# A change to a kernel

A Trainium2 kernel in raw Bass. Each change is traced through the code before it is run; then its result is given, and at the end why.

## The inputs

From the reference program:

~~~python
D_MODEL = 1024
BATCH = 1
SEQ = 256
DEPTH = 1
RET_HEADS = 4
RET_HEAD_DIM = D_MODEL // 2 // RET_HEADS
RET_WIDTH = RET_HEADS * RET_HEAD_DIM
RET_CHUNK = 128
DN_HEADS = 4
DN_HEAD_DIM = D_MODEL // 2 // DN_HEADS
DN_WIDTH = DN_HEADS * DN_HEAD_DIM
DN_CHUNK = 64
CONV_WIDTH = 4
ROPE_THETA = 10000.0
N_GROUPS = 4
EXPERTS_PER_GROUP = 8
N_EXPERTS = N_GROUPS * EXPERTS_PER_GROUP
TOP_K = 2
D_EXPERT = D_MODEL // 2
N_MOD = 6
NORM_EPS = 1e-6
IN_COLS = 4 * RET_WIDTH + 4 * DN_WIDTH + 2 * DN_HEADS
N_MIXERS = 4
EPS = 1e-6
POOL_WINDOWS = (2, 4, 8, 16)
POOL_GROUP = D_MODEL // len(POOL_WINDOWS)
S5_GROUP = 16
S5_GROUPS = D_MODEL // S5_GROUP
S5_STATE = 64
S5_DT_MIN = 1e-3
S5_DT_MAX = 1e-1
LRU_WIDTH = D_MODEL
LRU_BLOCKS = 4
LRU_BLOCK = LRU_WIDTH // LRU_BLOCKS
LRU_CONV = 4
LRU_C = 8.0
SB_HEADS = 16
SB_HEAD_DIM = D_MODEL // SB_HEADS
SB_Q_BLOCK = 128
FFN_HIDDEN = 2816
FFN_CONV = 3
_drawn_inputs = setup_inputs
def setup_inputs(seed=0):
    out = dict(first_inputs(seed))
    for name, value in second_inputs(seed + 1).items():
        if name != "x":
            out[name + "_2"] = value
    return out
def setup_inputs(seed=0):
    import zlib
    import numpy as np
    out = dict(_drawn_inputs(seed))
    spreads = {}
    factors = {'norm1_w': 3.449,
     'dn_norm_w': 4.595,
     'norm2_w': 3.37,
     'b_group': 23.52,
     'b_expert': 4.678,
     'final_norm_w': 102.77,
     'norm_mix_g_2': 74.585,
     'norm_ffn_g_2': 17.694,
     'pool_b_2': 123.33,
     'ffn_conv_b_2': 34.54}
    for name, (base, spread) in spreads.items():
        noise = np.random.default_rng([zlib.crc32(name.encode()), seed]).standard_normal(out[name].shape)
        drawn = base * np.exp(spread * noise) if base else spread * noise
        out[name] = __import__('jax').numpy.asarray(drawn.astype(out[name].dtype))
    for name, factor in factors.items():
        out[name] = (out[name] * factor).astype(out[name].dtype)
    return out
~~~

## The kernel

This version passes the check below. Parts that the changes do not touch are left out, as marked.

~~~python
from contextlib import ExitStack
import numpy as np
import concourse.bass as bass
from concourse import mybir
ALU = mybir.AluOpType
ACT = mybir.ActivationFunctionType
AX = mybir.AxisListType.X
F32 = mybir.dt.float32
F32R = mybir.dt.float32r
I32 = mybir.dt.int32
U32 = mybir.dt.uint32
R = 4
SLOTS = 64
NBLK = 256 // SLOTS
NE = 32
SPARE = 9999.0
# ... lines 17 to 22 stand in the diff
        self.sem, self.n, self.at = sem, 0, {}
    def up(self, *name):
        self.n += 1
        if name:
            self.at[name] = self.n
        return self.sem, 1
    def now(self):
        return self.sem, self.n
    def of(self, *name):
        return self.sem, self.at[name]
class Banks:
    def __init__(self):
        self.turn, self.count, self.kept, self.at = 0, [0] * 8, set(), {}
# ... lines 36 to 40 left out
    def take(self, name, keep):
        while self.turn % 8 in self.kept:
            self.turn += 1
        b = self.turn % 8
        self.turn += 1
        self.count[b] += 1
        self.at[name] = (b, self.count[b])
        if keep:
            self.kept.add(b)
        return b, self.count[b]
class Slots:
    def __init__(self):
        self.count, self.at, self.before, self.inside = {}, {}, {}, {}
    def place(self, name, s, transfers=1):
        self.count[s] = self.count.get(s, 0) + transfers
        self.before[name] = self.inside.get(s)
        self.inside[s] = name
        self.at[name] = (s, self.count[s])
class Route:
    def __init__(self, sem, p, jobs, done, bank_free, banks):
        self.p, self.jobs = p, jobs
        self.mm = done
        self.high_rows, self.low_rows, self.spread_ready = (sem(p + n) for n in ("high_rows", "low_rows", "spread_ready"))
        self.picked, self.silu_done = sem(p + "picked"), sem(p + "silu_done")
        self.bank_free, self.banks = bank_free, banks
    def drained(self, *name):
        b, k = self.banks.at[name]
        return self.bank_free[b], k
def weights_after(i):
    if i == NE - 2:
        return (NE - 1,)
    return (i + 2,) if i + 2 < NE - 1 else ()
# ... lines 73 to 85 left out
        same = (p[:, None] // (2 * b)) == (p[None, :] // (2 * b))
# ... lines 87 to 103 left out
def late_constants():
# ... lines 105 to 107 left out
    for w in WINDOWS:
# ... lines 109 to 111 left out
        own = np.where((u - (s + 128) >= 0) & (u - (s + 128) < w), 1.0 / w, 0.0) - (u == s + 128)
# ... lines 113 to 115 left out
    at, out = 0, {}
# ... lines 117 to 120 left out
def program(nc, I, out):
    where, n_const = layout()
    ctx = ExitStack()
    with ctx:
        def sb(name, shape, dt=F32):
            return ctx.enter_context(nc.sbuf_tensor(name, shape, dt))
        def sem(name):
            return ctx.enter_context(nc.semaphore(name))
        C = sb("consts", [128, 258])
        with ExitStack() as room_v:
            vrow = room_v.enter_context(nc.sbuf_tensor("vrow", [128, 1024], F32))
        vrow_r = sb("vrow_r", [128, 1024], F32R)
        with ExitStack() as room_w:
            ring = room_w.enter_context(nc.sbuf_tensor("ring", [128, R, 4096], F32))
        ring_r = sb("ring_r", [128, R, 4096], F32R)
        X = sb("X", [128, 2, 1024])
        with ExitStack() as room_g:
            gates = room_g.enter_context(nc.sbuf_tensor("gates", [128, 2, 1024], F32))
        gates_r = sb("gates_r", [128, 2, 1024], F32R)
# ... lines 140 to 146 stand in the diff
        room_a = ctx.enter_context(ExitStack())
        def sa(name, shape):
            return room_a.enter_context(nc.sbuf_tensor(name, shape, F32))
        arena = sa("arena", [128, 3, 4096])
        proj = sa("proj", [128, 5, 2, 512])
        with ExitStack() as room_q:
            RQ = room_q.enter_context(nc.sbuf_tensor("RQ", [128, 8, 256], F32))
        RQr = room_a.enter_context(nc.sbuf_tensor("RQ_r", [128, 8, 256], F32R))
        with ExitStack() as room_h:
            hT = room_h.enter_context(nc.sbuf_tensor("hT", [128, 8, 256], F32))
        hTr = room_a.enter_context(nc.sbuf_tensor("hT_r", [128, 8, 256], F32R))
        CB = sa("consts2", [128, n_const - 258])
        part_ = sa("part", [128, 2, 512])
        stacks = sa("stacks", [128, 3, 128])
        WR = sa("WR", [128, 8, 36])
        room_a.close()
        AH, AL = (sb(k, [128, 22, 256], F32R) for k in ("act_h", "act_l"))
        WH, WL = (sb(k, [128, 2, 2048], F32R) for k in ("w_h", "w_l"))
        HH, HL = (sb(k, [128, 8, 256], F32R) for k in ("h_h", "h_l"))
        held = nc.dram_tensor("held", (128, 1024), F32, kind="Internal").ap()
        held_r = nc.dram_tensor("held_r", (128, 1280), F32, kind="Internal").ap()
        PS = [ctx.enter_context(nc.psum_tensor(f"ps{i}", [128, 512], F32)) for i in range(8)]
        def cst(name):
            a, n = where[name]
            return C[:, a:a + n] if a < 258 else CB[:, a - 258:a - 258 + n]
        s_at = [0]
# ... lines 173 to 179 stand in the diff
            n = int(np.prod(shape))
            a = w_at[0]
            w_at[0] += n
            assert w_at[0] <= 1024
# ... lines 184 to 199 left out
        def tok(n):
            return slice(n * 128, (n + 1) * 128)
        ident, incl, strict, ones = cst("ident"), cst("incl"), cst("strict"), cst("ones")
        eps, sel, half = cst("eps"), cst("sel"), cst("nhalf")
# ... lines 204 to 222 left out
        first_at = where["incl"][0] - 258
        w2_first = [CB[:, first_at:first_at + 1024], CB[:, first_at + 1024:first_at + 2048], gates[:, 1, :],
                    hT[:, 0:4, :].rearrange("p a b -> p (a b)")]
# ... lines 226 to 231 stand in the diff
        ss, rr = small(16), small(16)
        tms = [[small(8) for _ in range(3)] for _ in range(2)]
        cols, ccol = small(56), small(8)
        crep = small(256).rearrange("p (a b) -> p a b", a=8)
        modc = small(32).rearrange("p (a c) -> p a c", a=4)
        ab = small(16).rearrange("p (n h) -> p n h", n=2)
        z, az, gl, beta, ea, GC, EG, BE = (small(8).rearrange("p (n h) -> p n h", n=2) for _ in range(8))
        eal = small(4)
        angles_at = s_at[0]
        ang, kk_, cs, sn = (small(128).rearrange("p (n f) -> p n f", n=2) for _ in range(4))
        posf = small(2)
        room = small(1024)
        rt = [room[:, 256 * i:256 * i + 256].rearrange("p (h f) -> p h f", h=4) for i in range(4)]
        OR = [room[:, 512 * n:512 * n + 512].rearrange("p (h d) -> p h d", h=4) for n in range(2)]
        ab_turned = room[:, 0:256]
        AB = room[:, 256:512].rearrange("p (c n) -> p c n", c=8)
        KT = small(512).rearrange("p (h d) -> p h d", h=4)
        seg_slot = (0, 1, None, 2, 3, None)
        heads4 = "p (h d) -> p h d"
        def tap(q, c):
            return cols[:, 12 * q + c:12 * q + c + 1]
        def mixed(n, side):
# ... lines 254 to 259 stand in the diff
        L = ws(2, 36)
        lg = L[:, :, 0:4]
        gm, ohg, sc_g, m2_g = ws(2, 1), ws(2, 4), ws(2, 4), ws(2, 1)
# ... lines 263 to 265 left out
        ohg4 = ohg.unsqueeze(3).to_broadcast([128, 2, 4, 8])
        M = [ws(2, 4, 8), ws(2, 4, 8)]
        flat = [m.rearrange("p n g e -> p n (g e)") for m in M]
# ... lines 269 to 274 stand in the diff
        rows = hT[:, 5, :]
        XR = flat_p[:, 0:2048].rearrange("p (n d) -> p n d", n=2)
        XT2 = flat_p[:, 2048:3072].rearrange("p (e c s) -> p e c s", e=2, c=8)
# ... lines 278 to 294 stand in the diff
        pair_m = [small(2) for _ in range(2)]
        third = small(4).rearrange("p (n g) -> p n g", n=2)
        TH = MX[:, :, :].rearrange("p n (a t) -> p (n a) t", t=256)
        w_f = I["ffn_w_in_2"][0].rearrange("(c p) (a n) -> p c a n", p=128, a=2)
        w_o = I["ffn_w_out_2"][0].rearrange("(c p) n -> p c n", p=128)
# ... lines 300 to 304 left out
        mm, vd, ad, gd = (Tally(sem(n)) for n in ("matmuls_done", "vector_done", "scalar_done", "gpsimd_done"))
        bank_free = [sem(f"bank_free{b}") for b in range(8)]
        banks = Banks()
        slots = [ring[:, i, :] for i in range(R)] + [arena[:, i, :] for i in range(3)]
        slot_full = [sem(f"slot_full{s}") for s in range(R + 3)]
        half_full = [sem(f"half_full{s}") for s in range(R + 3)]
# ... lines 311 to 319 left out
        parts = [(kind, i, half) for kind, i in (("proj", 2), ("proj", 0), ("proj", 1), ("proj", 3), ("proj", 4))
                 for half in range(2)] + [("wo", j, half) for half in range(2) for j in range(2)]
        def part_views(s):
            kind, i, half = parts[s]
            slot, cs = units.at[kind, i][0], slice(2048 * half, 2048 * half + 2048)
            high = ring_r[:, HIGH, 2048 * (s % 2):2048 * (s % 2) + 2048]
# ... lines 326 to 332 stand in the diff
        for i, name in enumerate(moe_order):
            units.place(name, (2, 4, 5, 6, 0, 1, 3)[i % 7])
# ... lines 335 to 341 stand in the diff
        def filled(name):
            s, k = units.at[name]
            return slot_full[s], 16 * k
# ... lines 345 to 347 left out
        def drained(*name):
            b, k = banks.at[name]
            return bank_free[b], k
        (const_in, stacks_in, mods_in, consts2_in, x_in, early_in, small_in, gains_in,
         stored) = (sem(n) for n in ("const_in", "stacks_in", "mods_in", "consts2_in", "x_in", "early_in", "small_in",
                                     "gains_in", "stored"))
        ada_half = sem("ada_half")
        crep_ready, rows_ready, qk_ready, vn_ready, dn_rows, x1_ready = (
            sem(n) for n in ("crep_ready", "rows_ready", "qk_ready", "vn_ready", "dn_rows", "x1_ready"))
        chosen, places_ready, ffn_rows, split_ready, act_ready = (
            sem(n) for n in ("chosen", "places_ready", "ffn_rows", "split_ready", "act_ready"))
        silu_c, qkv_act, qk_squared, softplus_step, qk_exp, exp_decay, head_sq = (
            sem(n) for n in ("silu_c", "qkv_act", "qk_squared", "softplus_step", "qk_exp", "exp_decay", "head_sq"))
        gate_exp, second_sq, mix_rows, w_high, tap_ready, act_high = (
            sem(n) for n in ("gate_exp", "second_sq", "mix_rows", "w_high", "tap_ready", "act_high"))
        pow_ready, gate_rows, decay_ready, masked_ready, rotated, ret_rows, z_weighted, angles = (
            sem(n) for n in ("pow_ready", "gate_rows", "decay_ready", "masked_ready", "rotated", "ret_rows",
                             "z_weighted", "angles"))
        ab_zeroed, chunk_ready_a, chunk_ready_v = sem("ab_zeroed"), sem("chunk_ready_a"), sem("chunk_ready_v")
        rows_made, gated, router_scaled, h2_rows = (sem(n) for n in ("rows_made", "gated", "router_scaled", "h2_rows"))
        gains_zeroed, gains_high, gains_low = (sem(n) for n in ("gains_zeroed", "gains_high", "gains_low"))
        overflow_known, shares_ready = sem("overflow_known"), sem("shares_ready")
        split_high, split_low, rows_high, rows_low, mixed_high, gate2_in = (
            sem(n) for n in ("split_high", "split_low", "rows_high", "rows_low", "mixed_high", "gate2_in"))
        first_sq, third_sq, weighted_half, pool_scaled = (sem(n) for n in ("first_sq", "third_sq", "weighted_half", "pool_scaled"))
        main = Route(sem, "", [(e, 0) for e in range(NE)], mm, bank_free, banks)
        more = Route(sem, "more_", [(e, blk) for e in range(NE) for blk in range(1, NBLK)],
                     Tally(sem("more_matmuls_done")), [sem(f"more_bank_free{b}") for b in range(8)], Banks())
        more_full, more_used = [sem(f"more_full{i}") for i in range(3)], {}
        more_vd = Tally(sem("more_vector_done"))
        spilled, restored = sem("spilled"), sem("restored")
        more_places_ready, more_shares_ready = sem("more_places_ready"), sem("more_shares_ready")
        def tensor_program(pe):
            def take(*name, keep=False):
                b, k = banks.take(name, keep)
                if k > 1:
                    pe.wait_ge(bank_free[b], k - 1)
                return PS[b]
            def turn_over(n):
                b = banks.next()
                if banks.count[b]:
                    pe.wait_ge(bank_free[b], banks.count[b])
                for _ in range(n):
                    pe.matmul(PS[b][:, 0:256], ident, C[:, 0:256], start=True, stop=True)
# ... lines 392 to 401 left out
            def four_chunks(ps, s, n, kind, first=False, final=False):
                half = parts[s][2]
                _, high, low = part_views(s)
# ... lines 405 to 409 left out
            def ada(j, half=None):
                w = unit(("ada", j), 512)
                ps = take("ada", j)
                if half:
                    pe.wait_ge(half, 16)
# ... lines 415 to 458 left out
            second = column_total(1, 0)
# ... lines 460 to 513 left out
            def project(s):
                _, seg, half = parts[s]
# ... lines 516 to 660 left out
            def w_out(n, j, g):
                s = parts.index(("wo", j, g))
                pe.wait_ge(mixed_high, 2 * g + n + 1)
                pe.wait_ge(split_high, s + 1)
                four_chunks(wo[n, j], s, n, 0, first=(g == 0))
                pe.wait_ge(split_low, s + 1)
                four_chunks(wo[n, j], s, n, 1)
                pe.wait_ge(*drained("m_turned", n, g))
                i = four_chunks(wo[n, j], s, n, 2, final=(g == 1))
                if g:
                    i.then_inc(*mm.up("wo", n, j))
                elif n:
                    i.then_inc(*mm.up("part", s))
# ... lines 674 to 681 left out
            for i in range(2):
                pe.wait_ge(*drained("ada", 10 + i))
                t = pe.matmul(ps[64 * i:64 * i + 64, :], sel[:, 0:64], late_part[i], start=True, stop=True)
            t.then_inc(*mm.up("gate2"))
            w_out(0, 0, 1)
            w_out(0, 1, 1)
            turn_mixed(1, 1)
            def turn_x1(n):
# ... lines 690 to 723 stand in the diff
            pe.matmul(ps[:, 32:64], ones, SM[:, 0, :], start=True, stop=False)
            pe.matmul(ps[:, 32:64], strict, SM[:, 1, :], start=False, stop=True).then_inc(*mm.up("rank"))
            ps = take("sizes")
# ... lines 727 to 749 left out
            def aside(i):
                if i == 3:
                    ps = take("fcol")
                    pe.transpose(ps[:, 0:96], stacks[0:96, 1, :], ident[0:96, 0:96])
                    pe.transpose(ps[:, 96:192], stacks[0:96, 2, :], ident[0:96, 0:96]).then_inc(*mm.up("fcol"))
# ... lines 755 to 760 left out
            def past_first():
                for b in range(8):
                    if b not in banks.kept:
                        pe.wait_ge(bank_free[b], banks.count[b])
# ... lines 765 to 768 left out
                for b in range(8):
                    if more.banks.count[b]:
                        pe.wait_ge(more.bank_free[b], more.banks.count[b])
# ... lines 772 to 780 left out
            counts = mm.n, banks.turn, list(banks.count), set(banks.kept)
            with pe.If(some < 1):
                second_half()
            mm.n, banks.turn, banks.count, banks.kept = counts
            with pe.Else():
                past_first()
                second_half()
        def expert_weights(E, kind, i):
# ... lines 789 to 794 stand in the diff
            full = (more_full[s], 16 * (i + 1))
            return ring[:, s, :].rearrange("p (a b) -> p a b", b=1024 if kind == "w2" else 512), full, full
        def tensor_experts(pe, E, acc, low, high, aside, before_first, behind_first):
            end = NE if E is main else high
            def take(*name, keep=False):
                b, k = E.banks.take(name, keep)
                if k > 1:
                    pe.wait_ge(E.bank_free[b], k - 1)
                return PS[b]
# ... lines 804 to 815 left out
            def up(i):
                u1, half1, full1 = expert_weights(E, "w1", i)
                u3, half3, full3 = expert_weights(E, "w3", i)
                ps = take("up", i)
                for k in range(8):
                    if k % 4 == 0:
                        pe.wait_ge(*E.drained("pick", i // 2, k // 4))
                        pe.wait_ge(*(half1 if k == 0 else full1))
                    pe.matmul(ps[0:SLOTS, :], XTe[i % 2][:, k, :], u1[:, k, :], start=(k == 0), stop=(k == 7))
                    if k % 4 == 0:
                        pe.wait_ge(*(half3 if k == 0 else full3))
                    t = pe.matmul(ps[64:64 + SLOTS, :], XTe[i % 2][:, k, :], u3[:, k, :], start=(k == 0), stop=(k == 7))
                    if k == 3:
                        t.then_inc(*E.mm.up("up_half", i))
                t.then_inc(*E.mm.up("up", i))
            def turn_h(i):
                ps = take("turn_h", i)
                src = HD[i % 2].rearrange("s (p c) -> s c p", c=4)
                pe.wait_ge(*E.drained("up", i))
                for c in range(4):
                    t = pe.transpose(ps[:, c * SLOTS:(c + 1) * SLOTS], src[:, c, :], ident[0:SLOTS, 0:SLOTS])
                t.then_inc(*E.mm.up("turn_h", i))
            def down(i):
                u2, half2, full2 = expert_weights(E, "w2", i)
                ps = take("down", i)
                pe.wait_ge(*E.drained("turn_h", i))
# ... lines 842 to 848 stand in the diff
                    if k == 1:
                        t.then_inc(*E.mm.up("down_half", i))
                t.then_inc(*E.mm.up("down", i))
            def combine(i):
                pe.wait_ge(E.spread_ready, i + 1)
                if E is main and i == NE - 1:
# ... lines 855 to 861 left out
            def combine_last(i):
                pe.wait_ge(*E.drained("down", i))
                for n in range(2):
                    for j in range(2):
                        own = slice(64 * j, 64 * j + 64)
# ... lines 867 to 894 left out
        def tensor_last(pe, take, turn_over):
# ... lines 896 to 970 left out
            acc = [take("out", a) for a in range(4)]
# ... lines 972 to 987 left out
        def vector_program(ve):
            pow_at = [0]
            def full(*name):
                ve.wait_ge(*mm.of(*name))
                return PS[banks.at[name][0]]
            def free(*name):
                return bank_free[banks.at[name][0]], 1
# ... lines 995 to 1019 left out
                ve.tensor_tensor(modc[:, s4, :], ps[:, :, 0], b_mod[:, seg, :], ALU.add).then_inc(*free("columns", seg))
# ... lines 1021 to 1105 left out
                ve.tensor_tensor(AT[:, n], v4(ps), BT[:, n], ALU.mult).then_inc(*free("at", n))
# ... lines 1107 to 1163 left out
            ve.tensor_tensor(UK, v4(ps), DEC[:, 0, :, 127:128].to_broadcast([128, 4, 128]), ALU.mult).then_inc(*free("u0"))
# ... lines 1165 to 1182 left out
            def mixed_low(n, g):
                ps = full("m_turned", n, g)
                ve.wait_ge(mixed_high, 2 * g + n + 1)
                ve.tensor_tensor(hTr[:, 4 * g:4 * g + 4, tok(n)], ps[:, :].rearrange("p (c t) -> p c t", c=4),
                                 row_high[g][:, :, tok(n)].bitcast(F32), ALU.subtract).then_inc(*free("m_turned", n, g))
# ... lines 1188 to 1200 left out
            ve.wait_ge(*drained("columns", 4))
# ... lines 1202 to 1204 left out
            ve.tensor_tensor(WRS, WR[:, :, :], modc[:, 3, :].unsqueeze(2).to_broadcast([128, 8, 36]), ALU.mult).then_inc(router_scaled, 1)
            ve.wait_ge(gate2_in, 32)
            ve.tensor_tensor(g2x, full("gate2")[:, :], bias2, ALU.add).then_inc(*free("gate2"))
            def residual(n, j):
                ps = full("wo", n, j)
                ve.wait_ge(*vd.now())
                ve.tensor_tensor(part_[:, j, :], ps[:, :], gates[:, 0, 512 * j:512 * j + 512], ALU.mult).then_inc(*free("wo", n, j))
                ve.wait_ge(*drained("wo", n, j))
                ve.tensor_tensor(X[:, n, 512 * j:512 * j + 512], X[:, n, 512 * j:512 * j + 512], part_[:, j, :],
                                 ALU.add).then_inc(*(x1_ready, 1) if j else vd.up())
# ... lines 1215 to 1220 stand in the diff
            residual(1, 0)
            copy_x1(0)
            newton(rr[:, 0:1], [q[:, 0:1] for q in tms[0]])
            vd.at["rr0",] = vd.n
# ... lines 1225 to 1232 stand in the diff
                ve.scalar_tensor_tensor(L[:, n, :], full("logits", n)[:, 0:36], rr[:, n:n + 1], rb, ALU.mult, ALU.add).then_inc(*free("logits", n))
            ve.wait_ge(*drained("logits", 0))
            ve.wait_ge(*drained("logits", 1))
            e_all = L[:, :, 4:36].rearrange("p n (g e) -> p n g e", g=4)
            rev_all = cst("rev8").unsqueeze(1).unsqueeze(1).to_broadcast([128, 2, 4, 8])
            def by_group(m):
                return m.unsqueeze(3).to_broadcast([128, 2, 4, 8])
            def before_last():
                ve.wait_ge(vd.sem, vd.n - 1)
# ... lines 1242 to 1307 left out
            def shares():
                ve.wait_ge(*mm.of("shares", 0, 3))
                ve.tensor_copy(of_block(gate_of, 0), PS[banks.at["shares", 0][0]][:, 0:NE]).then_inc(*free("shares", 0))
# ... lines 1311 to 1385 left out
        def vector_experts(ve, E, end, aside, places, gate_values, behind_first, middle):
            def full(*name):
                ve.wait_ge(*E.mm.of(*name))
                return PS[E.banks.at[name][0]]
            def free(*name):
                return E.bank_free[E.banks.at[name][0]], 1
            def up(i):
                ps = full("up", i)
                ve.wait_ge(E.silu_done, i + 1)
                if i > 1:
                    ve.wait_ge(*E.mm.of("turn_h", i - 2))
                ve.tensor_tensor(HD[i % 2], SL[i % 2], ps[64:64 + SLOTS, :], ALU.mult).then_inc(*free("up", i))
            def turn_h(i):
                ps = full("turn_h", i)
                if i > 1:
                    ve.wait_ge(*E.mm.of("down", i - 2))
                ve.tensor_copy(HTe[i % 2], ps[:, 0:4 * SLOTS].rearrange("p (c s) -> p c s", c=4)).then_inc(*free("turn_h", i))
            def gated_rows(i):
# ... lines 1404 to 1411 left out
                ve.scalar_tensor_tensor(YG, ps[:, :], gate_of[:, col:col + 1], g2x, ALU.mult, ALU.mult).then_inc(*free("down", i))
            def low_part(i):
                for j in range(2):
                    own, other = slice(64 * j, 64 * j + 64), slice(64 - 64 * j, 128 - 64 * j)
# ... lines 1416 to 1424 left out
            up(0)
            for i in range(end):
                before_last = E is main and i == NE - 2
# ... lines 1428 to 1436 stand in the diff
                    behind_first()
                gated_rows(i)
                if not (E is main and i in (NE - 3, NE - 1)):
# ... lines 1440 to 1566 left out
        def scalar_program(ac):
            def full(*name):
                ac.wait_ge(*mm.of(*name))
                return PS[banks.at[name][0]]
            def free(*name):
                return bank_free[banks.at[name][0]], 1
# ... lines 1573 to 1586 left out
            def ada(j):
# ... lines 1588 to 1595 left out
                if j in (6, 7, 8, 9):
                    half = slice(64 * (j % 2), 64 * (j % 2) + 64)
# ... lines 1598 to 1612 left out
            def higher(s):
                kind, i, _ = parts[s]
                src, high, _ = part_views(s)
# ... lines 1616 to 1663 left out
            def turn_rotated(seg):
                for n in range(2):
                    ps = full("rq", seg, n)
                    ac.copy(RQ[:, 4 * seg:4 * seg + 4, tok(n)], v4(ps)).then_inc(*free("rq", seg, n))
# ... lines 1668 to 1682 left out
            ac.copy(KT, v4(full("kt"))).then_inc(*free("kt"))
# ... lines 1684 to 1714 left out
            def turn_mixed(n, g):
                ps = full("m_turned", n, g)
                ac.copy(row_high[g][:, :, tok(n)], ps[:, :].rearrange("p (c t) -> p c t", c=4)).then_inc(mixed_high, 1)
# ... lines 1718 to 1739 left out
            def turned(n):
                ps = full("x1_turned", n, 0)
                ac.copy(hT[:, 0:4, tok(n)], ps[:, :].rearrange("p (c t) -> p c t", c=4)).then_inc(*free("x1_turned", n, 0))
            def normed_rows(n):
                ac.activation(XR[:, n, :].rearrange("t (c p) -> t c p", c=8), X[:, n, :].rearrange("t (p c) -> t c p", c=8),
                              ACT.Copy, scale=rr[:, n:n + 1]).then_inc(h2_rows, 1)
# ... lines 1746 to 1759 stand in the diff
            ac.activation(eg, eg, ACT.Exp).then_inc(gate_exp, 1)
# ... lines 1761 to 1766 stand in the diff
                    ac.copy(gain_parts[0:4, :], gain_in).then_inc(gains_high, 1)
# ... lines 1768 to 1775 stand in the diff
                some = ac.value_load(flag_i[0:1, 0:1], min_val=0, max_val=1)
                with ac.If(some > 0):
                    ac.wait_ge(spilled, 64)
# ... lines 1779 to 1781 left out
            scalar_experts(ac, main, NE, aside, middle)
# ... lines 1783 to 1792 left out
        def scalar_experts(ac, E, end, aside, middle):
            def up(i):
                ac.wait_ge(*E.mm.of("up", i))
                ps = PS[E.banks.at["up", i][0]]
                if i > 1:
                    ac.wait_ge(*E.drained("up", i - 2))
                ac.activation(SL[i % 2], ps[0:SLOTS, :], ACT.Silu).then_inc(E.silu_done, 1)
            def high(i):
                if i > 1:
                    ac.wait_ge(*E.mm.of("combine", i - 2))
                ac.wait_ge(*E.drained("down", i))
                for j in range(2):
                    own = slice(64 * j, 64 * j + 64)
                    ac.copy(YB[i % 2][own, j, :], YG[own, :]).then_inc(E.high_rows, 1)
# ... lines 1807 to 1823 left out
        def scalar_last(ac, full, free, row_squares):
# ... lines 1825 to 1852 left out
            for c in range(1, 8, 2):
                ac.activation(hT[:, c, :], full("mix", c)[:, 0:256], ACT.Copy, scale=fcol[:, 176 + c:177 + c]).then_inc(*free("mix", c))
# ... lines 1855 to 1860 left out
            for n in range(2):
                for g in range(2):
                    ps = full("f_turned", n, g)
                    ac.copy(HH[:, 4 * g:4 * g + 4, tok(n)], ps[:, :].rearrange("p (c t) -> p c t", c=4)).then_inc(act_high, 1)
# ... lines 1865 to 1897 left out
        def gpsimd_program(po):
            def power(scale, eps_val, src, tmp):
                m, y, _ = tmp
                po.tensor_scalar(m, src, scale, eps_val, ALU.mult, ALU.add).then_inc(*gd.up())
                po.wait_ge(*gd.now())
                po.tensor_tensor(y, m, half.to_broadcast([128, src.shape[1]]), ALU.pow).then_inc(pow_ready, 1)
            def row_power(*name, n):
                po.wait_ge(*ad.of(*name))
                power(1.0 / 1024, 1e-6, ss[:, n:n + 1], [q[:, 0:1] for q in tms[n]])
            def head_power(turn, n):
                po.wait_ge(*vd.of("head_sum", turn))
                power(1.0 / 128, 1e-6, ss[:, 4 * n + 4:4 * n + 8], [q[:, 4:8] for q in tms[n]])
            po.memset(AB, 0.0).then_inc(ab_zeroed, 1)
            po.wait_ge(const_in, 16)
            for n in range(2):
                row_power("x_sq", n, n=n)
            po.wait_ge(*vd.of("gates"))
            for n in range(2):
                po.tensor_copy(GR[:, n], heads_bc(gl[:, n, :])).then_inc(gate_rows, 1)
                po.tensor_copy(BR[:, n], heads_bc(beta[:, n, :])).then_inc(gate_rows, 1)
            po.wait_ge(*mm.of("dn", 2, 3))
            for g in range(2):
                po.wait_ge(rows_high, g + 1)
                po.tensor_tensor(hTr[:, 4 * g:4 * g + 4, :], hT[:, 4 * g:4 * g + 4, :], row_high[g].bitcast(F32),
# ... lines 1922 to 1934 left out
            def rotate(seg, n):
# ... lines 1936 to 1943 left out
                for q, (xa, tr) in enumerate(((x1, cb), (x2, sb_), (x2, cb), (x1, sb_))):
                    po.tensor_tensor(rt[q], xa, tr, ALU.mult).then_inc(*gd.up())
                po.wait_ge(*gd.now())
# ... lines 1947 to 1963 left out
            po.tensor_copy(posf, posi[:, :]).then_inc(*gd.up())
            po.wait_ge(consts2_in, 16)
            po.wait_ge(*gd.now())
            for n in range(2):
                po.tensor_scalar(ang[:, n, :], cst("freq"), posf[:, n:n + 1], None, ALU.mult).then_inc(*gd.up())
            po.wait_ge(*gd.now())
            po.tensor_scalar(kk_, ang, float(1 / (2 * np.pi)), None, ALU.mult).then_inc(*gd.up())
            po.wait_ge(*gd.now())
            po.tensor_scalar(kk_, kk_, MAGIC, None, ALU.add).then_inc(*gd.up())
            po.wait_ge(*gd.now())
            po.tensor_scalar(kk_, kk_, -MAGIC, None, ALU.add).then_inc(*gd.up())
            for cc in (C1, C2, C3):
                po.wait_ge(*gd.now())
                po.tensor_scalar(cs, kk_, -cc, None, ALU.mult).then_inc(*gd.up())
                po.wait_ge(*gd.now())
                po.tensor_tensor(ang, ang, cs, ALU.add).then_inc(*gd.up())
            po.wait_ge(*gd.now())
# ... lines 1981 to 1998 left out
            row_power("x1_sq", 0, n=0)
            row_power("x1_sq", 1, n=1)
            po.wait_ge(*mm.of("logits", 1))
# ... lines 2002 to 2007 stand in the diff
                             ident[64:128, 96:100].unsqueeze(2).to_broadcast([64, 4, 128]), ALU.add).then_inc(gains_zeroed, 1)
            gpsimd_last(po)
        def gpsimd_last(po):
            def root(y, m):
                po.tensor_tensor(y, m, half.to_broadcast([128, m.shape[1]]), ALU.pow).then_inc(pow_ready, 1)
# ... lines 2013 to 2023 left out
        def sync_program(sp):
            def used(name):
                if name == ("high",):
                    return mm.of("wo", 1, 1)
                kind, i = name
# ... lines 2029 to 2037 left out
            def used_half(name):
                kind = name[0]
# ... lines 2040 to 2042 left out
            def load(name, src):
                s, _ = units.at[name]
# ... lines 2045 to 2053 left out
            w_out = I["w_out"][0, :, :].rearrange("(c p) n -> p c n", p=128)
# ... lines 2055 to 2062 left out
            s, _ = units.at["ada", 3]
# ... lines 2064 to 2071 left out
            sp.dma_start(alog, I["a_log"][0, :].partition_broadcast(128)).then_inc(early_in, 16)
            sp.dma_start(dtb, I["dt_bias"][0, :].partition_broadcast(128)).then_inc(early_in, 16)
            sp.dma_start(CB[:, :], I["consts"][:, 258:n_const]).then_inc(consts2_in, 16)
# ... lines 2075 to 2101 left out
            for i in range(2):
                sp.dma_start(bias2[64 * i:64 * i + 64, :],
                             I["b_ada"][0, 5120 + 512 * i:5632 + 512 * i].partition_broadcast(64)).then_inc(gate2_in, 16)
# ... lines 2105 to 2110 left out
            sp.dma_start(CB[:, first_at:first_at + 2048].rearrange("p (a b) -> p a b", b=1024), w2_src[:, 0:2, :]).then_inc(first_a, 16)
# ... lines 2112 to 2115 left out
            def load_halves(*names):
                for half in range(2):
                    for name in names:
                        s, _ = units.at[name]
                        src = expert(*name)
                        a, inner = src.shape[1] // 2, src.shape[2]
                        dst = slots[s].rearrange("p (a b) -> p a b", b=inner)
                        old = units.before[name]
                        if old is None or old[0] == "dn":
                            sp.wait_ge(*mm.of("o1"))
                            sp.wait_ge(ret_rows, 2)
                        else:
                            sp.wait_ge(*(used(old) if half else used_half(old)))
                        if half:
                            sp.dma_start(dst[:, a:, :], src[:, a:, :]).then_inc(slot_full[s], 16)
                        else:
                            sp.dma_start(dst[:, 0:a, :], src[:, 0:a, :]).then_inc(half_full[s], 16)
            load_halves(("w1", 0))
            load_halves(("w3", 0))
            load_halves(("w1", 1), ("w3", 1))
            def load_rest(i):
                if i:
                    load_halves(("w2", i))
# ... lines 2139 to 2151 stand in the diff
            sp.wait_ge(*mm.of("down_half", FIRST[0]))
            sp.dma_start(CB[:, first_at:first_at + 2048].rearrange("p (a b) -> p a b", b=1024), w2_src[:, 0:2, :]).then_inc(first_a, 16)
            sp.wait_ge(*mm.of("down", FIRST[0]))
            for k in (2, 3):
                sp.dma_start(w2_first[k], w2_src[:, k, :]).then_inc(first_b, 16)
            for i in range(3, MIDDLE - 1):
                load_rest(i)
            load_halves(("w2", MIDDLE - 1))
            sp.wait_ge(overflow_known, 1)
            some = sp.value_load(flag_i[0:1, 0:1], min_val=0, max_val=1)
            with sp.If(some > 0):
                sp.wait_ge(*mm.of("down", MIDDLE - 1))
                N = len(more.jobs)
                sp.wait_ge(main.spread_ready, MIDDLE)
                sp.wait_ge(main.low_rows, 2 * MIDDLE)
                sp.wait_ge(*main.drained("up", MIDDLE))
                for g in range(2):
                    sp.wait_ge(*main.drained("pick", MIDDLE // 2, g))
# ... lines 2170 to 2175 left out
                def load_more(s, i):
                    kind = ("w1", "w3", "w2")[s]
                    src = expert(kind, more.jobs[i][0])
                    if i:
                        sp.wait_ge(*more.mm.of("down" if kind == "w2" else "up", i - 1))
# ... lines 2181 to 2198 left out
            s, _ = units.at["mixer",]
            sp.wait_ge(*used(units.before["mixer",]))
            sp.dma_start(slots[s][:, 0:1536], I["late"]).then_inc(slot_full[s], 16)
            sp.dma_start(slots[s][:, 2048:4096].rearrange("p (a b) -> p a b", b=256),
                         I["pool_w_2"][0].rearrange("g (c p) d -> p (g c) d", p=128)).then_inc(slot_full[s], 16)
# ... lines 2204 to 2212 left out
            for u in range(11):
                s, _ = units.at["fin", u]
# ... lines 2215 to 2218 left out
            for u in range(6):
                nk = min(4, 22 - 4 * u)
                s, _ = units.at["fout", u]
# ... lines 2222 to 2226 left out
        def ffn_part(h):
            s, _ = units.at[ffn_unit(h)]
# ... lines 2229 to 2236 left out
        def _(eng):
            tensor_program(eng)
        @block.vector
        def _(eng):
            vector_program(eng)
        @block.scalar
        def _(eng):
            scalar_program(eng)
        @block.gpsimd
        def _(eng):
            gpsimd_program(eng)
        @block.sync
        def _(eng):
# ... lines 2250 to 2271 left out
~~~

## The check

Each version is built for the chip and then run in the instruction-level simulator with its race detector on. The run must end, and the outputs must be finite and agree with the reference within bounds. A version can fail by a data race, a semaphore race, a deadlock, NaN or inf, wrong values, a read of memory that it has not written, or a refusal by the build. The simulator fills memory that was never written with NaN and refuses most reads of bytes that still belong to an earlier tile.

## Change 1, to the kernel above

~~~diff
--- before.py
+++ after.py
@@ -17,6 +17,7 @@
 MIDDLE = NE // 2
 SMALL_LOADS = 12 * 16
 WINDOWS = (2, 4, 8, 16)
+SECOND = 1
 FIRST = (0, 2)
 class Tally:
     def __init__(self, sem):
@@ -140,7 +141,7 @@
         with ExitStack() as room_m:
             MX = room_m.enter_context(nc.sbuf_tensor("MX", [128, 2, 1024], F32))
         MXr = sb("MX_r", [128, 2, 1024], F32R)
-        S = sb("S", [128, 3250])
+        S = sb("S", [128, 3286])
         posi = sb("posi", [128, 2], I32)
         row_of, gate_of = sb("row_of", [128, 128]), sb("gate_of", [128, 128])
         flag_i = sb("flag_i", [128, 1], I32)
@@ -173,7 +174,7 @@
         def small(n):
             a = s_at[0]
             s_at[0] += n
-            assert s_at[0] <= 3250
+            assert s_at[0] <= 3286
             return S[:, a:a + n]
         w_at = [0]
         def ws(*shape):
@@ -226,6 +227,7 @@
         late_part = [RQ[:, 4 + 2 * n:6 + 2 * n, :].rearrange("p a b -> p (a b)") for n in range(2)]
         flat_p = proj[:, :, :, :].rearrange("p a b c -> p (a b c)")
         bias2, g2x = flat_p[:, 1536:2048], flat_p[:, 4608:5120]
+        rb_parts = small(36)
         dnw, alog, dtb, rb = small(128), small(4), small(4), small(36)
         b_mod = small(48).rearrange("p (s c) -> p s c", s=6)
         gain = small(16).rearrange("p (a c) -> p a c", a=2)
@@ -254,6 +256,7 @@
             return MX[:, n, 512 * side:512 * side + 512].rearrange(heads4, h=4)
         def segment(seg, n):
             return proj[:, seg, n, :].rearrange(heads4, h=4)
+        w2_second = [vrow[:, :], gates[:, 0, :], room, RQ[:, 0:4, :].rearrange("p a b -> p (a b)")]
         WRS = S[:, angles_at:angles_at + 288].rearrange("p (c n) -> p c n", c=8)
         pick = hT[:, 4:6, :].rearrange("p a b -> p (a b)")[:, 0:4 * SLOTS].rearrange("p (n e s) -> p n e s", e=2, n=2)
         v_ffn, v_fin, v_psc, v_pb = gates[:, 1, :], room, gates[:, 0, :], vrow[:, :]
@@ -269,6 +272,7 @@
         SM, slot, cnt = ws(2, 32), ws(2, 2), ws(1)
         pps, place_of = [ws(2, 32), ws(2, 32)], ws(2, 32)
         Q = [KT[:, i, :] for i in range(4)]
+        LS = KT[:, 0:2, :].rearrange("p a b -> p (a b)")
         gate = small(4).rearrange("p (k n) -> p k n", k=2)
         eg, zs, e2, den = ws(2, 4), ws(2, 1), ws(2, 1), ws(2, 1)
         fcol = small(192)
@@ -278,17 +282,17 @@
         XTe = [flat_p[:, 2048 + 512 * i:2560 + 512 * i].rearrange("p (c s) -> p c s", c=8) for i in range(2)]
         HD = [flat_p[0:SLOTS, 3072 + 512 * i:3584 + 512 * i] for i in range(2)]
         HTe = [flat_p[:, 4096 + 256 * i:4352 + 256 * i].rearrange("p (c s) -> p c s", c=4) for i in range(2)]
-        SL = [RQ[0:SLOTS, 2 * i:2 * i + 2, :].rearrange("p a b -> p (a b)") for i in range(2)]
+        SL = [flat_p[64:64 + SLOTS, 3072 + 512 * i:3584 + 512 * i] for i in range(2)]
         YG = RQ[:, 6:8, :].rearrange("p a b -> p (a b)")
         SPREAD = [RQr[:, 4 + i, :] for i in range(2)]
         SPREAD_LAST = RQ[:, 4 + (NE - 1) % 2, :]
         YB = [MXr[:, i, :].rearrange("p (j c) -> p j c", j=2) for i in range(2)]
         ROWC = "p (c n) -> p c n"
         GAINS = (("pool_scale_2", v_psc), ("pool_b_2", v_pb), ("final_norm_w", v_fin), ("norm_ffn_g_2", v_ffn))
-        gain_in = flat_p[64:68, 3072:4096]
-        gain_parts = RQr[64:128, 0:4, :].rearrange("p a b -> p (a b)")
+        gain_in = CB[64:68, first_at:first_at + 1024]
+        gain_parts = hTr[64:128, 0:4, :].rearrange("p a b -> p (a b)")
         gain_sel = hTr[64:128, 6:8, :].rearrange("p a b -> p (a b)").rearrange("p (r t) -> p r t", r=4)
-        FIRST_GAIN = 6
+        FIRST_GAIN = 7
         YP = pool_[:, 0:4096].rearrange("p (q n c) -> p q n c", q=2, n=2)
         V = [YP[:, 0, n, :] for n in range(2)]
         sv, both = small(2), small(4).rearrange("p (n q) -> p n q", n=2)
@@ -326,7 +330,7 @@
             return ring[:, slot, cs], high, ring_r[:, slot, cs]
         moe_order = [("w1", 0), ("w3", 0), ("w1", 1), ("w3", 1)]
         for i in range(NE):
-            if i not in FIRST:
+            if i not in FIRST and i != SECOND:
                 moe_order += [("w2", i)]
             for k in weights_after(i):
                 moe_order += [("w1", k), ("w3", k)]
@@ -335,7 +339,7 @@
         units.place(("mixer",), 0, 2)
         for i, name in enumerate([("fin", u) for u in range(11)] + [("fout", u) for u in range(6)]):
             units.place(name, (1, 3, 2, 0)[i % R], 2 if name[0] == "fin" else 1)
-        first_a, first_b = sem("first_down_a"), sem("first_down_b")
+        first_a, first_b, second_in = sem("first_down_a"), sem("first_down_b"), sem("second_down")
         def unit(name, inner):
             s, _ = units.at[name]
             return slots[s].rearrange("p (a b) -> p a b", b=inner)
@@ -690,34 +694,51 @@
                 pe.wait_ge(x1_ready, n + 1)
                 for g in range(2):
                     four_turned(("x1_turned", n, g), lambda c: eights(X[:, n, :], 4 * g + c))
-            def logits(n):
-                ps = take("logits", n)
+            def logit_parts(n):
+                ps = take("logit_parts", n)
                 if n == 0:
                     pe.wait_ge(router_scaled, 1)
                 pe.wait_ge(*drained("x1_turned", n, 0))
                 pe.wait_ge(*drained("x1_turned", n, 1))
-                for k in range(8):
-                    i = pe.matmul(ps[:, 0:36], hT[:, k, tok(n)], WRS[:, k, :], start=(k == 0), stop=(k == 7))
+                for k in range(4):
+                    for half in range(2):
+                        i = pe.matmul(ps[64 * half:64 * half + 36, 0:128], WRS[:, 4 * half + k, :], hT[:, 4 * half + k, tok(n)],
+                                      start=(k == 0), stop=(k == 3))
+                i.then_inc(*mm.up("logit_parts", n))
+            def logits(n):
+                ps = take("logits", n)
+                pe.wait_ge(*drained("logit_parts", n))
+                for half in range(2):
+                    own = slice(64 * half, 64 * half + 36)
+                    i = pe.matmul(ps[:, 0:36], LS[own, tok(n)], ident[own, own], start=(half == 0), stop=(half == 1))
                 i.then_inc(*mm.up("logits", n))
-            w_out(1, 0, 1)
-            turn_x1(0)
-            w_out(1, 1, 1)
-            banks.kept.clear()
-            ps = take("rb")
-            pe.wait_ge(*drained("columns", 3))
-            for k in range(8):
-                i = pe.matmul(ps[:, 0:36], modc[:, 2, k:k + 1].to_broadcast([128, 128]), WR[:, k, 0:36],
-                              start=(k == 0), stop=(k == 7))
-            i.then_inc(*mm.up("rb"))
-            turn_x1(1)
-            logits(0)
-            logits(1)
-            acc = []
-            for n in range(2):
+            def start_sums(n):
                 for j in range(2):
                     acc.append(take("x2", n, j, keep=True))
                     pe.matmul(acc[-1][:, :], ident, X[:, n, 512 * j:512 * j + 512], start=True, stop=False)
-            turn_over(1)
+            ps = take("rb_parts")
+            pe.wait_ge(*drained("columns", 3))
+            for k in range(2):
+                for q in range(4):
+                    i = pe.matmul(ps[32 * q:32 * q + 32, 0:36], modc[:, 2, 4 * k + q:4 * k + q + 1].to_broadcast([128, 32]),
+                                  WR[:, 4 * k + q, 0:36], start=(k == 0), stop=(k == 1))
+            i.then_inc(*mm.up("rb_parts"))
+            w_out(1, 0, 1)
+            turn_x1(0)
+            ps = take("rb")
+            pe.wait_ge(*drained("rb_parts"))
+            pe.matmul(ps[:, 0:36], sel, rb_parts, start=True, stop=True).then_inc(*mm.up("rb"))
+            w_out(1, 1, 1)
+            banks.kept.clear()
+            acc = []
+            start_sums(0)
+            turn_x1(1)
+            logit_parts(0)
+            logit_parts(1)
+            logits(0)
+            logits(1)
+            start_sums(1)
+            turn_over(4)
             ps = take("rank")
             pe.wait_ge(chosen, 1)
             pe.matmul(ps[:, 0:32], strict, SM[:, 0, :], start=True, stop=True)
@@ -789,6 +810,8 @@
             if E is main and kind == "w2" and i in FIRST:
                 turn = FIRST.index(i) + 1
                 return w2_first, (first_a, 16 * turn), (first_b, 32 * turn)
+            if E is main and kind == "w2" and i == SECOND:
+                return w2_second, (second_in, 32), (second_in, 64)
             if E is main:
                 return unit((kind, i), 1024 if kind == "w2" else 512), filled_half((kind, i)), filled((kind, i))
             s = ("w1", "w3", "w2").index(kind)
@@ -842,7 +865,7 @@
                 for k in range(4):
                     if k % 2 == 0:
                         pe.wait_ge(*(half2 if k == 0 else full2))
-                    w = u2[k] if E is main and i in FIRST else u2[:, k, :]
+                    w = u2[k] if E is main and i in (*FIRST, SECOND) else u2[:, k, :]
                     pe.matmul(ps[0:SLOTS, :], HTe[i % 2][:, k, :], w[:, 0:512], start=(k == 0), stop=(k == 3))
                     t = pe.matmul(ps[64:64 + SLOTS, :], HTe[i % 2][:, k, :], w[:, 512:1024],
                                   start=(k == 0), stop=(k == 3))
@@ -1215,6 +1238,7 @@
             residual(0, 0)
             residual(0, 1)
             mixed_low(1, 1)
+            ve.tensor_copy(rb_parts, full("rb_parts")[:, 0:36]).then_inc(*free("rb_parts"))
             def copy_x1(n):
                 ps = full("x1_turned", n, 1)
                 ve.tensor_copy(hT[:, 4:8, tok(n)], ps[:, :].rearrange("p (c t) -> p c t", c=4)).then_inc(*free("x1_turned", n, 1))
@@ -1225,8 +1249,12 @@
             residual(1, 1)
             ve.tensor_tensor(rb, rb, full("rb")[:, 0:36], ALU.add).then_inc(*free("rb"))
             copy_x1(1)
+            def copy_logits(n):
+                ve.tensor_copy(LS[0:100, tok(n)], full("logit_parts", n)[0:100, 0:128]).then_inc(*free("logit_parts", n))
+            copy_logits(0)
             newton(rr[:, 1:2], [q[:, 0:1] for q in tms[1]])
             vd.at["rr",] = vd.n
+            copy_logits(1)
             ve.wait_ge(*drained("rb"))
             ve.wait_ge(*vd.of("rr"))
             for n in range(2):
@@ -1428,9 +1456,9 @@
                 if i % 2 == 0 and i + 2 < end:
                     vector_pick(ve, E, i + 2)
                     vector_pick(ve, E, i + 3)
+                turn_h(i)
                 if i + 1 < end and not before_last:
                     up(i + 1)
-                turn_h(i)
                 if before_last:
                     low_part(i - 1)
                 if behind_first and i == 0:
@@ -1746,14 +1774,14 @@
             turned(0)
             ac.wait_ge(*vd.of("rr0"))
             normed_rows(0)
-            turned(1)
             ac.wait_ge(x1_ready, 2)
             row_squares("x1_sq", 1, src=X[:, 1, :], junk=MX[:, 1, :], to=ss[:, 1:2])
+            turned(1)
             ac.wait_ge(*vd.of("rr"))
             normed_rows(1)
-            for r, (name, _) in enumerate(GAINS):
-                row = I[name] if name == "final_norm_w" else I[name][0, :]
-                ac.dma_start(gain_in[r:r + 1, :], row.partition_broadcast(1)).then_inc(gains_in, 16)
+            second = I["w2"][0][SECOND].rearrange("(p c) n -> p c n", c=4)
+            for k in range(4):
+                ac.dma_start(w2_second[k], second[:, k, :]).then_inc(second_in, 16)
             ac.wait_ge(*drained("columns", 3))
             scalar_rows(ac, main, 0)
             ac.wait_ge(*vd.of("eg"))
@@ -1761,6 +1789,11 @@
             ac.wait_ge(*vd.of("e2"))
             ac.activation(e2, e2, ACT.Exp).then_inc(gate_exp, 1)
             def aside(i):
+                if i == FIRST_GAIN - 3:
+                    ac.wait_ge(*mm.of("down", FIRST[-1]))
+                    for r, (name, _) in enumerate(GAINS):
+                        row = I[name] if name == "final_norm_w" else I[name][0, :]
+                        ac.dma_start(gain_in[r:r + 1, :], row.partition_broadcast(1)).then_inc(gains_in, 16)
                 if i == FIRST_GAIN - 2:
                     ac.wait_ge(gains_in, 64)
                     ac.wait_ge(gains_zeroed, 2)
@@ -1768,8 +1801,6 @@
                 q = i - FIRST_GAIN
                 if 0 <= q < 8:
                     row = GAINS[q // 2][1]
-                    if row is v_ffn:
-                        ac.wait_ge(*mm.of("down", FIRST[-1]))
                     ac.copy(row[:, col_range(q % 2)], full("gain", q)[:, :]).then_inc(*free("gain", q))
             def middle():
                 ac.wait_ge(overflow_known, 1)
@@ -2002,6 +2033,7 @@
             for j in range(4):
                 po.tensor_scalar(rows[:, 64 * j:64 * j + 64], cst("places")[:, 0:64], 64.0 * j, None, ALU.add).then_inc(rows_made, 1)
             po.wait_ge(rows_made, 4)
+            po.wait_ge(*mm.of("down", FIRST[-1]))
             po.memset(gain_parts.bitcast(F32), 0.0).then_inc(gains_zeroed, 1)
             po.wait_ge(gains_zeroed, 1)
             po.tensor_tensor(gain_sel, ident[64:128, 64:68].unsqueeze(2).to_broadcast([64, 4, 128]),
@@ -2139,13 +2171,12 @@
                 for k in weights_after(i):
                     load_halves(("w1", k), ("w3", k))
             load_rest(0)
-            load_halves(("w2", 1))
+            load_halves(("w1", 3))
             sp.wait_ge(*mm.of("wo", 1, 1))
             sp.dma_start(w2_first[2], w2_src[:, 2, :]).then_inc(first_b, 16)
             sp.wait_ge(*mm.of("logits", 1))
             sp.dma_start(w2_first[3], w2_src[:, 3, :]).then_inc(first_b, 16)
-            for k in weights_after(1):
-                load_halves(("w1", k), ("w3", k))
+            load_halves(("w3", 3))
             for k in weights_after(2):
                 load_halves(("w1", k), ("w3", k))
             w2_src = I["w2"][0][FIRST[1]].rearrange("(p c) n -> p c n", c=4)
~~~

### Trace

1. Hunks in order.
- `SECOND = 1`; `S` grows from 3250 to 3286 columns.
- `rb_parts = small(36)`.
- `w2_second` covers `vrow`, `gates[:, 0, :]`, `room` and `RQ[:, 0:4, :]`.
- `LS` covers `KT[:, 0:2]`.
- `SL` moves from `RQ` to partitions 64:128 of `flat_p`. `gain_in` moves to `CB`, `gain_parts` to `hTr`, and `FIRST_GAIN` becomes 7.
- `moe_order` drops `("w2", 1)`. New semaphore `second_in`.
- PE: `rb_parts`, a split `logit_parts`/`logits`, `start_sums`, and new bank takes.
- `expert_weights` and `down`: expert 1 reads `w2_second`.
- Vector: copies of `rb_parts` and of logit parts; `turn_h(i)` moves before `up(i + 1)`.
- Scalar: `turned(1)` moves later, four DMAs fill `w2_second`, and the gain DMAs move into `aside`.
- GpSimd: a wait on `down` of expert 2. Sync: new order of loads.

2. Space: `rb_parts` takes 36 columns, and 3250 + 36 = 3286 equals the new assertion. It sits before `angles_at`, so later views shift together. Closed.

3. `rb_parts`: four column tiles `ps[32 * q:32 * q + 32, 0:36]`, K = 128. Trip k = 0 starts q = 0..3, and k = 1 stops them. Does one start clear another group? The Trainium skill's PSUM page gives the zero region as bank times written quadrants, and the four are distinct quadrants. The vector copies all 128 rows, all written. PE waits `drained("rb_parts")` before the matmul with `sel`. Constants below 258 include `sel`, already used as `sel[:, 0:64]`; its full width and values are left out.

4. Can the wait for `rb_parts` block? PE issues it before `w_out(1, 0, 1)`; vector copies it after `mixed_low(1, 1)`, whose input `turn_mixed(1, 1)` PE has already issued. No cycle. `rb` is drained after `residual(1, 1)`, which needs PE's later `w_out(1, 1, 1)`, and PE does not wait on that drain before it.

5. Banks after `kept.clear()`: call the first take b. x2(0,0) and x2(0,1) take b and b+1 and are kept; x1_turned(1,·) take b+2 and b+3, logit_parts b+4 and b+5, logits b+6 and b+7. x2(1,·) skip the kept pair and take b+2 and b+3, drained by `turned(1)` and `copy_x1(1)`. Both logit parts waited on those drains. `start_sums(0)` reads `X[:, 0, :]` after `x1_ready >= 1`. Closed.

6. `logit_parts`: outputs lie at rows 0:36 and 64:100, quadrants 0–1 and 2–3, so interleaved groups keep their bits. `copy_logits` reads rows 0:100, and rows 36:64 are not outputs of these matmuls. Do they matter? `logits` uses only `LS[0:36]` and `LS[64:100]`. The rows hold what earlier bank users left; those lines are partly omitted, but banks such as x1_turned receive 128-row results.

7. `logits`: half 0 contracts partitions 0:36 and half 1 contracts 64:100, both into `ps[:, 0:36]`. The two matmuls come from different row tiles, write one bank and have no wait between them. The Trainium skill's PSUM page says different row tiles may not access one bank at the same time, and software must keep them apart. On silicon this is a hazard. Whether the simulator's detector covers two TensorE writes does not follow from the code, as its matmuls also complete in program order. It stays a possible bank conflict.

8. Expert 1 weights. Scalar issues, back to back: `for k in range(4): ac.dma_start(w2_second[k], second[:, k, :]).then_inc(second_in, 16)`. Prior users: `gates[:, 0]` was read by `residual`, and scalar has waited `x1_ready >= 2`. That count also follows wo(1,1), so the earlier reads of `RQ` are past. `vrow` and `room` belong to earlier phases whose lines are omitted. Four transfers raise one semaphore to 64 in all.

9. The reads: `expert_weights` returns `w2_second, (second_in, 32), (second_in, 64)`. In `down(1)`, k = 0 executes `pe.wait_ge(second_in, 32)`, then k = 0 and 1 read `w2_second[0]` and `[1]`; k = 2 waits for 64. Does 32 mean that transfers 0 and 1 have landed? Scalar waits nothing between the four, so all can be in flight. Each adds 16 as separate engine increments. The Trainium skill's DMA page says completion is not FIFO per issuing engine, and that two in-flight transfers on one semaphore let a wait pass before the earlier has landed. For instance transfers 0, 2 and 3 can give 16 + 8 + 8 = 32 with transfer 1 incomplete.

10. Does anything else order them? PE's other waits before `down(1)` include `drained("turn_h", 1)` and the weight waits of `up`; none concerns `second_in`. Compare `w2_first`: chunks 0 and 1 come in one DMA on `first_a` (16 per turn), chunks 2 and 3 on `first_b`, awaited at their full 32 per turn. `load_halves` likewise separates `half_full` from `slot_full`. Only `second_in` is awaited at half its outstanding total. The wait at 32 can be met by different increments: a semaphore race, with a data race on `gates[:, 0, :]` or `vrow` behind it.

11. Remaining places. `SL` occupies partitions 64:128 and `HD` 0:64 of the same columns, so they are disjoint; `HD`'s multiply has one SBUF and one PSUM input. `gain_in` overlays `w2_first[0]`; scalar waits `down` of expert 2 before its DMA. `gain_parts` overlays `w2_first[3]`; GpSimd waits the same. Gain copies into `vrow`, `room` and `gates` start at i = 7, after that wait, so `down(1)` is past.

12. Vector's swap: `turn_h(i)` on PE needs `drained("up", i)`, which vector has given, and no wait turns circular in the printed lines. Load order: `("w1", 3)` is index 6, slot 3, the place `("w2", 1)` had; `("w3", 3)` is index 7, slot 2, and waits on `("w1", 0)`. Issue and placement orders agree.

13. Ranking: the row-tile pair in `logits` comes earlier, but it is doubtful that the simulator reports it. The partial wait on `second_in` stands on every schedule: four unordered transfers share the count, and PE acts on half of it. The forecast is a semaphore race at `(second_in, 32)`, with a bank conflict as the lesser alternative.

Verdict before the run: it fails with a semaphore race (chance of passing: 17 in 100).

### Result

The version failed with a data race.

~~~text
PsumBankConflict: PSUM bank conflict (core 0): PE WRITE(ps4) and the earlier PE WRITE(ps4) both use PSUM bank 4, partitions 0-31, and nothing orders them: the earlier instruction is PE instruction #954 and engine PE is only synchronized with PE instructions through #945. PSUM collision: two Tensor Engine matmuls from different row tiles (stationary operands at SBUF partitions 0 and 64, tiling mode 64x128) write the same PSUM bank quadrant (partitions 0-127 and 0-127) without ordering. The PE array runs different row tiles of one tiling mode concurrently; on trn2 this is NRT error 1004 (PSUM_COLLISION) at 4 or more fp32 columns per matmul and silently wrong sums at 1-2 columns.
Prior Instruction I-1328 :  PE Matmult wait:S[bank_free2]>=17 out=[dt.float32@ps4_set:[[512, 128], [1, 36]]] in=[dt.float32@consts_set:[[258, 36], [1, 36]], dt.float32@S_set+2326:[[3286, 36], [1, 128]]] start_tensor_calc=True stop_tensor_calc=False tile_size=(64, 128) tile_position=(0, 0) 
Current Instruction I-1329 :  PE Matmult out=[dt.float32@ps4_set:[[512, 128], [1, 36]]] in=[dt.float32@consts_set+16576:[[258, 36], [1, 36]], dt.float32@S_set+212630:[[3286, 36], [1, 128]]] start_tensor_calc=False stop_tensor_calc=True tile_size=(64, 128) tile_position=(64, 0)  update:S[matmuls_done]++1
~~~

## Trying a fix

Step 7 found this: `logits(0)` issues I-1328 at row tile (0, 0) and I-1329 at (64, 0), both into ps4, with no wait between. Each pair needs an ordering wait. Step 9's unordered `second_in` transfers also lack ordering, so their count of 32 is mended too.

~~~diff
--- before.py
+++ after.py
@@ -712,4 +712,7 @@
                     own = slice(64 * half, 64 * half + 36)
                     i = pe.matmul(ps[:, 0:36], LS[own, tok(n)], ident[own, own], start=(half == 0), stop=(half == 1))
+                    if half == 0:
+                        i.then_inc(*mm.up())
+                        pe.wait_ge(*mm.now())
                 i.then_inc(*mm.up("logits", n))
             def start_sums(n):
@@ -812,5 +815,5 @@
                 return w2_first, (first_a, 16 * turn), (first_b, 32 * turn)
             if E is main and kind == "w2" and i == SECOND:
-                return w2_second, (second_in, 32), (second_in, 64)
+                return w2_second, (second_in, 64), (second_in, 64)
             if E is main:
                 return unit((kind, i), 1024 if kind == "w2" else 512), filled_half((kind, i)), filled((kind, i))
~~~

The first row tile now raises `matmuls_done` on completion, and PE waits for that count before the second writes the bank. `mm.up()` also shifts every later recorded count consistently. Expert 1 waits for all 64 increments, and scalar issues all four transfers without needing `down(1)`, so no cycle arises. The remaining risk is a hidden fault in left-out users of `vrow` or `room`, or in the moved gain loads; a pass is more likely than not. Chance of passing: 77 in 100.

The patched version passed the check.

The run confirms that the version passes with both edits; neither was tested alone, and nothing was run on a chip. The wait after half 0 cures the bank conflict and keeps the split contraction, but gives up the overlap of its two row tiles. Waiting for 64 also orders `w2_second`, but gives up starting `down(1)` on the first two chunks; a semaphore of their own would keep that.

## Why change 1 failed

The rule quoted in step 7 decides it: different row tiles may not write one bank at once, and software must order them. The message gives error 1004 from 4 columns, so a chip would be harmed at 36. Before the change, `hT[:, k, tok(n)]` with K = 128 kept `logits` inside one row tile. For `second_in`, increments ordered neither after the wait nor after those it counts race.

The trace in hindsight. Step 13 went wrong. Step 7 quoted the rule and the pair, then left it as "a possible bank conflict" because "its matmuls also complete in program order". That was only its reason to doubt that the detector reports the pair, and the rule about row tiles holds in spite of that order. The operands `LS[own, tok(n)]` at 0 and 64, and `ps[:, 0:36]` for both, settled the conflict before the run. Step 13 then ranked a later event first: `logits(0)` precedes `down(1)`, as step 13 itself admits.

Steps 9 and 10 reason rightly about the wait `(second_in, 32)`, but the failing run stopped before reaching it, and the patched version no longer has it. No run showed that fault by itself.

Step 5 says that both logit parts waited on the drains of x1_turned(1, ·). In the code `logit_parts(n)` waits on `drained("x1_turned", n, 0)` and `drained("x1_turned", n, 1)`, so only `logit_parts(1)` did. The bank count is not affected.

To carry over. Two matmuls of one tiling mode from different row tiles (here with operands that start at partitions 0 and 64) that write the same quadrant of one PSUM bank need a wait or an explicit drain between them, or banks of their own, whether or not they accumulate; TensorE queue order does not make this safe.
